# A change to a kernel

A Trainium2 kernel in raw Bass. Each change is traced through the code before it is run; then its result is given, and at the end why.

## The inputs

From the reference program:

~~~python
D_MODEL = 1024
BATCH = 1
SEQ = 256
DEPTH = 2
HEAD_DIM = 64
MOBA_HEADS = 8
MOBA_BLOCK = 256
MOBA_TOPK = 3
SB_HEADS = 8
MLA_HEADS = 8
MLA_Q_LORA = 256
MLA_KV_LORA = 128
MLA_NOPE = 64
MLA_ROPE = 32
MLA_V = 64
MLA_QK = MLA_NOPE + MLA_ROPE
ROPE_THETA = 500000.0
PARTIAL_ROT = HEAD_DIM // 4
Q_BLOCK = 128
D_FF = 2816
N_BRANCH = 3
BRANCH_W = 512
N_SUB = 3
EPS = 1e-6
MOBA_W = MOBA_HEADS * HEAD_DIM
SB_W = SB_HEADS * HEAD_DIM
SPLIT_1 = 3 * MOBA_W
SPLIT_2 = SPLIT_1 + 3 * SB_W
SPLIT_3 = SPLIT_2 + MLA_Q_LORA
SPLIT_4 = SPLIT_3 + MLA_KV_LORA
SPLIT_5 = SPLIT_4 + MLA_ROPE
N_IN = SPLIT_5 + N_BRANCH * D_MODEL
ROPE_THETA_2 = 10000.0
NORM_EPS = 1e-6
BIG = 1e9
NSA_HEADS = 8
NSA_KV_GROUPS = 2
NSA_HEADS_PER_GROUP = NSA_HEADS // NSA_KV_GROUPS
CMP_BLOCK = 32
CMP_STRIDE = 16
CMP_HIDDEN = 256
SLC_BLOCK = 64
SLC_TOPK = 16
WINDOW = 512
NSA_WIDTH = NSA_HEADS * HEAD_DIM
NSA_KV_WIDTH = NSA_KV_GROUPS * HEAD_DIM
DIFF_HEADS = 4
DIFF_QK_WIDTH = DIFF_HEADS * 2 * HEAD_DIM
def setup_inputs(seed=0):
    out = dict(first_inputs(seed))
    for name, value in second_inputs(seed + 1).items():
        if name != "x":
            out[name + "_2"] = value
    return out
def setup_inputs(seed=0):
    import zlib
    import numpy as np
    out = dict(_drawn_inputs(seed))
    spreads = {}
    factors = {'mla_q_norm': 4.281,
     'cmp_pos_k_2': 25.289,
     'cmp_k_w2_2': 2.675,
     'cmp_pos_v_2': 5.178,
     'diff_lq1_2': 4.712,
     'diff_lk1_2': 8.0,
     'diff_lq2_2': 3.483,
     'diff_lk2_2': 8.0,
     'diff_subln_2': 4.208,
     'sgu_norm_2': 8.0,
     'b_merge_2': 8.0,
     'sgu_b_2': 3.443,
     'ffn_norm_2': 2.92}
    for name, (base, spread) in spreads.items():
        noise = np.random.default_rng([zlib.crc32(name.encode()), seed]).standard_normal(out[name].shape)
        drawn = base * np.exp(spread * noise) if base else spread * noise
        out[name] = __import__('jax').numpy.asarray(drawn.astype(out[name].dtype))
    for name, factor in factors.items():
        out[name] = (out[name] * factor).astype(out[name].dtype)
    return out
~~~

## The kernel

This version passes the check below. Parts that the changes do not touch are left out, as marked.

~~~python
import math
from collections import Counter
from contextlib import ExitStack, contextmanager
import numpy as np
import concourse.bass as bass
from concourse import mybir
F32 = mybir.dt.float32
F32R = mybir.dt.float32r
I32 = mybir.dt.int32
ALU = mybir.AluOpType
ACT = mybir.ActivationFunctionType
AX = mybir.AxisListType
P = 128
S = 256
D = 1024
KD = D // P
DEPTH = 2
# ... lines 18 to 68 left out
LAYER1 = {
# ... lines 70 to 76 left out
    "bank_done": 8, "t2_ready": 27, "t_ready": 16, "tile_used": 105, "w_ready": 8, "x_ready": 9, "y_ready":
# ... lines 78 to 85 left out
    "tr_ready": 12,
# ... lines 87 to 89 left out
LAYER2 = {
    "a_ready": 11, "aux_out": 5, "aux_ready": 5, "cl_ready": 1, "cp_ready": 1, "cs_ready": 1, "ct_out": 1,
    "ct_ready": 2, "cx_ready": 1, "e_ready": 24, "fills": 32, "g_chunks": 11, "gates": 12, "gh_pre": 1,
    "gh_ready": 1, "gl_ready": 1, "gu_free": 11, "gb_ready": 11, "ga_ready": 11, "ub_ready": 11, "ua_ready": 11, "h_ready": 16, "hi_ready": 75, "hx_ready": 2,
    "lam_exp": 1, "lam_pre": 1, "lo_ready": 75, "m_free": 6, "merges": 6, "mh_ready": 2, "mix_done": 1,
    "ml_ready": 2, "o_ready": 20, "odt_ready": 4, "oh_ready": 4, "ol_ready": 1, "p_ready": 20, "pairs": 8,
    "part_ready": 4, "pj_out": 32, "pt_ready": 20, "raw_full0": 25, "raw_full1": 25, "raw_full2": 25,
# ... lines 97 to 108 stand in the diff
ADA_BESIDE_2 = {"ada_used": 4, "ada_full0": 2, "ada_full1": 2}
class Tally:
# ... lines 111 to 118 left out
    def counts(self, name):
        self.n[name] += 1
        return self.sems[name], UNIT.get(name, 1)
    def next(self, name, k=1):
        self.n[name] += k
        return self.sems[name], self.value(name, self.n[name])
# ... lines 125 to 129 left out
        before = Counter(self.n)
# ... lines 131 to 136 left out
        before = Counter(self.n)
# ... lines 138 to 146 left out
def build(nc, w, ada, xin, cin, posin, const_in, block1_in, par1_in, block2_in, norms2_in, final_in, out):
    ctx = ExitStack()
    with ctx:
# ... lines 150 to 156 left out
        hhi, hlo = hx[:, 0, :, :], hx[:, 1, :, :]
# ... lines 158 to 170 left out
        rstd = sb("rstd", [2, S])
# ... lines 172 to 176 left out
        norms2_all = sb("norms2_all", [DEPTH * 16])
        r_sums = sb("r_sums", [2, 2])
        x_sums = sb("x_sums", [2, 2])
        part = sb("part", [4])
        r_res = sb("r_res", [2])
        r_x = sb("r_x", [2])
# ... lines 183 to 196 left out
        ps = ctx.enter_context(nc.psum_tensor("ps", [P, 8, 512], F32))
# ... lines 198 to 206 left out
        def p1(layer, name, i=0, n=None):
            a, b = (layer * N_PAR1 + at for at in PAR1[name])
# ... lines 209 to 211 left out
        unit_x = set_a[:, 8:16, :].rearrange("p (t c) s -> p t (c s)", t=2)
        g_row = set_b[:, 4:8, :].rearrange("p c s -> p (c s)")
# ... lines 214 to 219 stand in the diff
        ident = c("ident")
# ... lines 221 to 227 stand in the diff
                 "rot_mla0", "rot_mla1", "rot_mla2", "rot_mla3",
                 "s_ready", "sm_ready", "e_ready", "p_ready", "t_ready", "pt_ready", "o_ready",
                 "yhi_ready", "y_ready",
                 "z_ready", "zm_ready", "l_ready", "sp_ready", "r_ready", "arg_ready", "w_ready",
                 "kr_ready", "m_free", "mh_ready", "ml_ready",
                 "aux_ready", "aux_out", "xb_ready", "cl_ready", "cs_ready", "cx_ready", "cp_ready",
# ... lines 234 to 236 left out
                 "xb32_ready", "hx_ready", "vq_ready", "odt_ready", "wt_ready"]
# ... lines 238 to 277 left out
        gate_sum = set_b[:, 0:2, :]
        up_sum = set_b[:, 2:4, :]
# ... lines 280 to 336 left out
        def _(sp):
# ... lines 338 to 406 left out
            at = DEPTH * B1_TILES + (DEPTH - 1) * B2_TILES
# ... lines 408 to 412 left out
            for i in (0, 1, 3):
                t, at = i // 2, slice(i % 2 * 512, i % 2 * 512 + 512)
# ... lines 415 to 418 left out
        def _(pe):
# ... lines 420 to 422 left out
            fresh_h = [False]
# ... lines 424 to 432 left out
            def tile():
                slot = T.n["lo_ready"] % RING
                pe.wait_ge(*T.next("lo_ready"))
                return slot
# ... lines 437 to 455 left out
                last.then_inc(*T.counts("tile_used"))
# ... lines 457 to 490 left out
                chunk(bank, slot, 1).then_inc(*T.counts("tile_used"))
# ... lines 492 to 508 left out
                last.then_inc(*T.counts("tile_used"))
# ... lines 510 to 512 left out
                    value_rows(slot, value_banks[t], t, 1).then_inc(*T.counts("tile_used" if t else "part_ready"))
# ... lines 514 to 520 left out
                last.then_inc(*T.counts("tile_used"))
# ... lines 522 to 524 left out
            def turn_rows(between=0):
                for t in range(2):
                    for c_ in range(2):
                        pe.wait_ge(*T.next("u1_ready" if (t, c_) == (1, 0) else "u_ready"))
                        for m in range(4 * c_, 4 * c_ + 4):
                            at = (m % 2) * S + t * P
# ... lines 531 to 571 left out
            def open_pair():
                k = T.n["pairs"]
                T.n["pairs"] += 1
                if k >= 1:
                    pe.wait_ge(*T.nth("y_ready", k))
# ... lines 577 to 652 left out
            def merge_branch(n, bank=6, between=lambda: None):
# ... lines 654 to 674 left out
                last.then_inc(*T.counts("tile_used"))
                if bank == 6:
# ... lines 677 to 682 stand in the diff
                                  [(hhi[:, 4 * lower + k, t * P:(t + 1) * P], hlo[:, 4 * lower + k, t * P:(t + 1) * P],
                                    whi[:, slot, k * 512:(k + 1) * 512], wlo[:, slot, k * 512:(k + 1) * 512])
                                   for k in range(4)], start=(lower == 0), stop=(lower == 1))
                pe.wait_ge(*T.next("ml_ready"))
                for c_ in range(2):
                    slot = tile()
                    rows(slot, 0, c_, 0)
                    rows(slot, 0, c_, 1).then_inc(*T.counts("tile_used"))
                pe.wait_ge(*T.next("ml_ready"))
                pe.wait_ge(*T.nth("pj_out", T.n["fills"]))
                wait_bank6()
                if gate is not None:
                    gate_row(gate)
# ... lines 696 to 702 stand in the diff
            def wide(bank, slot, k, i, first):
                mm(ps[:, bank + i, :].rearrange("p (a s) -> p a s", a=2),
                   whi[:, slot, k * 256 + i * P:k * 256 + (i + 1) * P], hx[:, :, k, :], start=first, stop=False)
            def narrow(bank, slot, k, i, end):
                return mm(ps[:, bank + i, 0:S], wlo[:, slot, k * 256 + i * P:k * 256 + (i + 1) * P], hhi[:, k, :],
                          start=False, stop=end)
            def features_fresh(bank):
                slot = tile()
                for k in range(KD):
                    pe.wait_ge(*T.next("h_ready"))
                    for i in range(2):
                        wide(bank, slot, k, i, k == 0)
# ... lines 715 to 720 stand in the diff
                for i in range(2):
                    for k in range(KD):
                        wide(bank, slot, k, i, k == 0)
                pe.wait_ge(*T.next("lo_ready"))
                for i in range(2):
# ... lines 726 to 737 stand in the diff
                pe.wait_ge(*T.next("a_ready"))
                if gate is not None:
                    gate_row(gate)
                for c_, t in ((0, 0), (1, 0), (0, 1), (1, 1)):
# ... lines 742 to 744 left out
                                        wlo[:, slot, cc * D + c_ * 512:cc * D + (c_ + 1) * 512]) for cc in range(2)],
                                      start=first, stop=end, skip=True)
# ... lines 747 to 754 stand in the diff
                    for parity in (1, 0):
                        gate_up()
                        down(parity)
                gate_up()
                down(1)
                down(0, end=True, gate=gate)
                if not more:
                    return
                keep_busy(34 if gate is not None else 18, 7)
                turn_rows(between=5 if gate is not None else 0)
                keep_busy(8, 2)
# ... lines 766 to 770 left out
            for layer in range(DEPTH):
                with T.layer(LAYER1):
# ... lines 773 to 794 left out
                    features(open_fill(), slot, width=128, chunks=1).then_inc(*T.counts("tile_used"))
# ... lines 796 to 799 left out
                    def beside_sticks(s):
                        if s == 0:
                            slot = tile()
                            bank = open_fill()
                            blocks(ps[0:96, bank, 0:S], [(whi[:, slot, k * 96:(k + 1) * 96],
                                                          wlo[:, slot, k * 96:(k + 1) * 96],
                                                          hhi[:, k, :], hlo[:, k, :]) for k in range(KD)])\
                                .then_inc(*T.counts("tile_used"))
                            weigh(moba, 6, "pt_ready")
                            wait_bank6()
                            pe.wait_ge(*T.next("sq_ready", 2))
# ... lines 811 to 817 left out
                        elif s == 2:
                            slot = tile()
                            wait_h(3)
                            for i in range(4):
# ... lines 822 to 829 left out
                                last.then_inc(*T.counts("tile_used" if i == 3 else "part_ready"))
                        elif s == 4:
# ... lines 832 to 840 left out
                            for t in range(2):
# ... lines 842 to 847 left out
                                last.then_inc(*T.counts("tile_used" if t == 1 else "part_ready"))
# ... lines 849 to 880 left out
            for layer in range(DEPTH):
                with T.layer(LAYER2):
# ... lines 883 to 890 left out
                        tokens(open_fill(), slot).then_inc(*T.counts("tile_used"))
                    slot = tile()
                    features(open_fill(), slot, width=128, chunks=1).then_inc(*T.counts("tile_used"))
# ... lines 894 to 911 left out
                            last.then_inc(*T.counts("tile_used"))
# ... lines 913 to 1001 left out
                    for i in range(2):
                        pe.wait_ge(*T.next("sq_ready"))
# ... lines 1004 to 1021 left out
                    merge_gate()
                    pe.wait_ge(*T.next("gl_ready"))
                    merge_branch(2)
# ... lines 1025 to 1031 stand in the diff
            A = nc.scalar.activation
            def split_high():
                k = T.n["hi_ready"]
                slot = k % RING
                act.wait_ge(*T.next(f"raw_full{slot}"))
                if k - (RING - 1) >= 1:
                    act.wait_ge(*T.nth("tile_used", k - (RING - 1)))
                A(whi[:, slot, :], raw[:, slot, :], ACT.Copy).then_inc(*T.counts("hi_ready"))
            def split_ahead():
                if T.n["hi_ready"] < T.n["tile_used"] + RING:
                    split_high()
            def tile_done(wait=True):
                split_ahead()
                if wait:
                    act.wait_ge(*T.next("tile_used"))
                else:
                    T.n["tile_used"] += 1
# ... lines 1049 to 1051 left out
            def take(dst, scale=1.0, rows=P):
                A(dst, taken(rows).rearrange("p (a s) -> p a s", a=2) if len(dst.shape) == 3 else taken(rows),
                  ACT.Copy, scale=scale).then_inc(*T.counts("pj_out"))
# ... lines 1055 to 1058 left out
            def take_second(dst):
                act.wait_ge(*T.nth("tile_used", T.n["tile_used"]))
# ... lines 1061 to 1064 left out
            def squares(src, n, ready, dst=None):
                for j in range(n // 2):
                    if ready:
                        act.wait_ge(*T.next(ready))
                    A((sq if dst is None else dst)[:, 2 * j:2 * j + 2, :], src[:, 2 * j:2 * j + 2, :], ACT.Square)\
                        .then_inc(*T.counts("sq_ready"))
# ... lines 1071 to 1074 left out
            def root(n=1, bank=6):
# ... lines 1076 to 1078 left out
                A(rstd[:, 0:n, :], rstd[:, 0:n, :], ACT.Exp, scale=-0.5).then_inc(*T.counts("rstd_ready"))
# ... lines 1080 to 1086 left out
            def row_root(sums, t, col, dst, ready, after=None):
                act.drain()
                if after:
                    act.wait_ge(*T.next(after))
                A(part[:, col:col + 1], sums[:, t, 1:2], ACT.Ln, bias=part[:, col:col + 1], scale=1.0 / D)
                act.drain()
                A(dst[:, t:t + 1], part[:, col:col + 1], ACT.Exp, scale=-0.5).then_inc(*ready)
            def x_square(t, c_):
                act.wait_ge(*T.next("x_ready"))
                add_square(x[:, t, side(c_)], t, c_, x_sums)
                if c_ == 0:
                    first_half(x_sums, t, 2 + t)
            def result_square(t, c_):
                add_square(ps[:, 2 * t + c_, :], t, c_, r_sums).then_inc(*T.counts("bsq_ready"))
                if c_ == 0:
                    first_half(r_sums, t, t)
            def unit_rows(order, more=True):
# ... lines 1104 to 1111 left out
                A(unit_x[:, 1, side(0)], x[:, 1, side(0)], ACT.Copy, scale=r_x[:, 1:2]).then_inc(*T.counts("u1_ready"))
            def sublayer_end(plain, order, dones, midway=None, more=True):
                if plain:
                    for i, name in enumerate(dones):
                        T.n[name] += 1
                        if i == 1 and midway:
                            midway()
                    unit_rows(order[0:3], more)
                    return
                for i, (t, c_) in enumerate(order):
                    act.wait_ge(*T.next(dones[i]))
                    result_square(t, c_)
                    if c_ == 1:
                        row_root(r_sums, t, t, r_res, T.counts("gb_rms" if t else "ga_rms"))
                    if i == 1 and midway:
                        midway()
                unit_rows(((0, 0), (0, 1), (1, 0)))
            def sublayer_begin(gain, shift=None, new_gain=True):
                if new_gain:
                    act.wait_ge(*T.next("mods_ready"))
                for m in range(KD):
                    if m % 2 == 0:
                        act.wait_ge(*T.next("tr_ready"))
                    src = ps[:, H_BANK[m // 2], m % 2 * S:(m % 2 + 1) * S]
                    if shift is None:
                        A(hhi[:, m, :], src, ACT.Copy, scale=gain[:, m:m + 1]).then_inc(*T.counts("t2_ready"))
                        continue
                    for dst in (h32, hhi) if m >= HI_BY_SCALAR else (h32,):
                        last = A(dst[:, m, :], src, ACT.Identity, scale=gain[:, m:m + 1], bias=shift[:, m:m + 1])
                    last.then_inc(*T.counts("t2_ready"))
            def pair_taken(dst, n_units):
                T.n["o_ready"] += n_units
                act.wait_ge(*T.nth("o_ready", T.n["o_ready"]))
                A(dst, ps[:, 3, 0:S], ACT.Copy).then_inc(*T.counts("yhi_ready"))
            def exps(ins, u, t0):
# ... lines 1147 to 1149 left out
                for i, (a, b) in enumerate(((0, 128), (128, 384))):
                    last = A(bufB[:, u % 2, a:b], bufA[:, u % 2, a:b], ACT.Exp, bias=nmax[:, u % 2, i:i + 1],
                             scale=-1.0, accum_out=esum[:, u % 2, i:i + 1])
                last.then_inc(*T.counts("e_ready"))
            def turned(ins, u, o0):
# ... lines 1155 to 1158 left out
                A(bufC[:, u % 2, :], ps[:, bank, 0:384], ACT.Copy).then_inc(*T.counts("pt_ready"))
# ... lines 1160 to 1206 left out
            def gate(i, columns, later):
# ... lines 1208 to 1212 left out
                for j in range(2):
                    last = A(gs[:, 2 * i + j, :], bank[:, j * S:(j + 1) * S], ACT.Identity if later else ACT.Tanh,
                             scale=0.5, bias=columns[:, j:j + 1])
# ... lines 1216 to 1238 left out
            def merged_part(half):
                act.wait_ge(*T.nth("m_free", T.n["gates"] // 2 - 1 + half))
                A(hhi[:, 4 * half:4 * half + 4, :], merged[:, 4 * half:4 * half + 4, :], ACT.Copy, scale=0.5)\
                    .then_inc(*T.counts("mh_ready"))
            def last_merge():
# ... lines 1244 to 1246 left out
                        tile_done(False)
                T.n["gates"] += 2
# ... lines 1249 to 1259 stand in the diff
            def ffn(plain, more=True):
                def gate_up():
                    tile_done()
                    if T.n["sil_ready"] >= 1:
                        act.wait_ge(*T.nth("gu_free", T.n["sil_ready"]))
                    A(gate_sum, ps[:, 4:6, S:2 * S], ACT.Copy).then_inc(*T.counts("gb_ready"))
                    split_ahead()
                    act.wait_ge(*T.next("ga_ready"))
                    A(gate_sum, gate_sum, ACT.Silu).then_inc(*T.counts("sil_ready"))
                    act.wait_ge(*T.next("tile_used"))
                    A(up_sum, ps[:, 6:8, S:2 * S], ACT.Copy).then_inc(*T.counts("ub_ready"))
                gate_up()
                gate_up()
                tile_done(False)
                with T.loop((NJ - 3) // 2, FFN_BODY):
                    for _ in range(2):
                        gate_up()
                        tile_done(False)
                gate_up()
                use_ln_exp()
                last_tile_done(more)
                T.n["tile_used"] += 1
                last_tile_done(more)
                sublayer_end(plain, ALONG, ("bank_done", "bank_done", "bank_done", "tile_used"), more=more)
# ... lines 1284 to 1304 left out
            for t, c_ in ALONG:
                A(unit_x[:, t, side(c_)], x[:, t, side(c_)], ACT.Copy, scale=r_x[:, t:t + 1])\
                    .then_inc(*T.counts("u1_ready" if (t, c_) == (1, 0) else "u_ready"))
            T.n["hi_ready"] += 1
            T.n["raw_full1"] += 1
            for layer in range(DEPTH):
                with T.layer(LAYER1):
                    sublayer_begin(modf[:, 0, 8:16], modf[:, 0, 0:8])
                    if layer == 0:
                        act.wait_ge(sems["raw_full1"], 16)
                        A(whi[:, 1, :], raw[:, 1, :], ACT.Copy).then_inc(sems["hi_ready"], 1)
# ... lines 1316 to 1340 left out
                    A(cq_raw[:, 2, :], taken()[:, 0:S], ACT.Copy).then_inc(*T.counts("pj_out"))
# ... lines 1342 to 1344 left out
                    def beside_sticks(s):
                        if s == 0:
# ... lines 1347 to 1349 left out
                            A(kr, ps[64:96, 4 + T.n["pj_out"] % 2, 0:S], ACT.Copy).then_inc(*T.counts("pj_out"))
                            for i in range(3):
                                act.wait_ge(*T.next("t2_ready"))
# ... lines 1353 to 1372 left out
                    A(sq[:, 0:2, :], cq_raw[:, 0:2, :], ACT.Square).then_inc(*T.counts("sq_ready"))
                    A(sq[:, 2, :], cq_raw[:, 2, :], ACT.Square).then_inc(*T.counts("sq_ready"))
# ... lines 1375 to 1384 left out
                    split_ahead()
                    turned(mla, 6, o0)
                    pair_taken(yhi[:, 0, 2, :], 2)
                    turned(mla, 7, o0)
                    merge_step(1, 2, 0)
# ... lines 1390 to 1396 stand in the diff
                with T.layer(LAYER2):
                    sublayer_begin(norms2_all[:, 16 * layer:16 * layer + 8], None, False)
# ... lines 1399 to 1412 left out
                    for i in range(2):
# ... lines 1414 to 1422 left out
                        act.wait_ge(*T.next("xb32_ready"))
                        A(xhi[i][:, 0:480], xb32[i], ACT.Copy).then_inc(*T.counts("hx_ready"))
                    tile_done()
                    A(gT[0:24, :], taken(24)[:, 0:S], ACT.Tanh, scale=0.5).then_inc(*T.counts("pj_out"))
                    def aux(dst, src):
                        act.wait_ge(*T.next("aux_ready"))
                        A(dst, src, ACT.Copy).then_inc(*T.counts("aux_out"))
# ... lines 1430 to 1498 left out
                    act.wait_ge(*T.next("y_ready", 8))
# ... lines 1500 to 1510 left out
                    A(rsum[:, 0, :], rsum[:, 0, :], ACT.Exp, scale=-0.5).then_inc(*T.counts("vr_ready"))
# ... lines 1512 to 1523 left out
                    A(yhi[:, 0, :, :], set_b[:, 0:4, :], ACT.Copy).then_inc(*T.counts("gh_ready"))
# ... lines 1525 to 1528 left out
                    T.n["gates"] += 12
                    merged_part(0)
# ... lines 1531 to 1538 stand in the diff
        @block.vector
        def _(v):
            T = Tally(v, sems)
            tt, ts, stt = nc.vector.tensor_tensor, nc.vector.tensor_scalar, nc.vector.scalar_tensor_tensor
            def over(ap, n, axis=1):
                shape = list(ap.shape)
                shape.insert(axis, n)
                return ap.unsqueeze(axis).broadcast_to(shape)
# ... lines 1547 to 1549 left out
            def split_low():
                slot = T.n["lo_ready"] % RING
                v.wait_ge(*T.next("hi_ready"))
                tt(wlo[:, slot, :], raw[:, slot, :], whi[:, slot, :].bitcast(F32), ALU.subtract)\
                    .then_inc(*T.counts("lo_ready"))
            def tile_done(wait=True):
                if T.n["lo_ready"] < T.n["tile_used"] + RING:
                    split_low()
                if wait:
                    v.wait_ge(*T.next("tile_used"))
                else:
                    T.n["tile_used"] += 1
            def ada_unit(out_ap):
                slot = T.n["ada_used"] % 2
                v.wait_ge(*T.next(f"ada_full{slot}"))
                nc.vector.tensor_tensor_reduce(adat[:, slot, :], adat[:, slot, :], cact[:, :], 1.0, 0.0,
                                               ALU.mult, ALU.add, out_ap).then_inc(*T.counts("ada_used"))
            def shift_scale(layer, s):
                v.drain()
                tt(modf[:, s, 0:16], modc[:, s, 0:16], p1(layer, "ada_b", 24 * s, 16), ALU.add)
                v.drain()
                stt(out=modf[:, s, 8:16], in0=modf[:, s, 8:16], scalar=1.0, in1=p1(layer, "norm_pre", 8 * s, 8),
                    op0=ALU.add, op1=ALU.mult)
                v.drain()
            def gate_of(layer, s, weight):
                v.drain()
                tt(modf[:, s, 16:24], modc[:, s, 16:24], p1(layer, "ada_b", 24 * s + 16, 8), ALU.add)
                v.drain()
                stt(out=modf[:, s, 16:24], in0=modf[:, s, 16:24], scalar=1.0, in1=p1(layer, "norm_post", 8 * s, 8),
                    op0=ALU.add, op1=ALU.mult)
                if weight != 1.0:
                    v.drain()
                    ts(modf[:, s, 16:24], modf[:, s, 16:24], weight, None, ALU.mult)
                v.drain()
# ... lines 1584 to 1587 left out
            def gated(t, c_):
                v.wait_ge(*T.next("bsq_ready"))
                tt(res[:, t, side(c_)], ps[:, 2 * t + c_, :], g_row[:, side(c_)], ALU.mult)
            def add_result(t, ready):
                v.drain()
                v.wait_ge(*T.next(ready))
                for c_ in range(2):
                    last = stt(out=x[:, t, side(c_)], in0=res[:, t, side(c_)], scalar=r_res[:, t:t + 1],
# ... lines 1596 to 1605 stand in the diff
                last = x[:, 1, side(1)]
                nc.vector.tensor_tensor_reduce(res[:, 1, side(1)], last, last, 1.0, 0.0, ALU.mult, ALU.add,
                                               x_sums[:, 1, 1:2]).then_inc(*T.counts("xsq_ready"))
            def unit_rows():
                for t, c_ in ((0, 0), (0, 1), (1, 1)):
                    if (t, c_) != (0, 1):
                        v.wait_ge(*T.next("x_rms"))
                    ts(unit_x[:, t, side(c_)], x[:, t, side(c_)], r_x[:, t:t + 1], None, ALU.mult)\
                        .then_inc(*T.counts("u_ready"))
            def take_gate():
                v.wait_ge(*T.next("grow_out"))
                nc.vector.tensor_copy(g_row, ps[:, 4:6, :].rearrange("p b s -> p (b s)"))
# ... lines 1618 to 1620 left out
            def sublayer_end(plain, order, dones, more=True):
                if not more:
                    for i, (t, c_) in enumerate(order):
                        add_plain(t, c_, dones[i])
                        if i == 2:
                            v.wait_ge(*T.next("x_rms"))
                            v.wait_ge(s_fnorm, 16)
                            final(0, 0)
                    square_last()
                    final(0, 1)
                    v.wait_ge(*T.next("x_rms"))
                    final(1, 0)
                    final(1, 1)
                    return
                if plain:
                    for i, (t, c_) in enumerate(order):
                        add_plain(t, c_, dones[i])
                else:
                    for name in dones:
                        T.n[name] += 1
                    v.drain()
                    for t, c_ in order:
                        gated(t, c_)
                        if c_:
                            add_result(t, "gb_rms" if t else "ga_rms")
                square_last()
                unit_rows()
            def sublayer_begin(gain=None):
                for m in range(KD):
                    if gain is not None:
                        if m % 2 == 0:
                            v.wait_ge(*T.next("t2_ready", 2))
                        stt(out=hlo[:, m, :], in0=ps[:, H_BANK[m // 2], m % 2 * S:(m % 2 + 1) * S],
                            scalar=gain[:, m:m + 1], in1=hhi[:, m, :].bitcast(F32), op0=ALU.mult,
                            op1=ALU.subtract).then_inc(*T.counts("h_ready"))
                        continue
                    v.wait_ge(*T.next("t2_ready"))
                    if m < HI_BY_SCALAR:
                        nc.vector.tensor_copy(hhi[:, m, :], h32[:, m, :])
                        v.drain()
# ... lines 1661 to 1666 stand in the diff
                v.nop().then_inc(*T.counts("gcol_ready"))
            def rope(plain, turned, dst, cos, sin, ready):
                v.wait_ge(*T.next(ready))
                tt(turned, turned, sin, ALU.mult)
                tt(plain, plain, cos, ALU.mult)
                v.drain()
                tt(dst, plain, turned, ALU.add).then_inc(*T.counts("rope_done"))
# ... lines 1674 to 1703 left out
            def pair_low(n, pair):
                v.wait_ge(*T.next("yhi_ready"))
                tt(ylo[:, n % 2, pair, :], ps[:, 3, 0:S],
                   yhi[:, n % 2, pair, :].bitcast(F32), ALU.subtract).then_inc(*T.counts("y_ready"))
# ... lines 1708 to 1724 left out
            def whole_taken(u, o0):
                v.wait_ge(*T.nth("o_ready", o0 + u + 1))
                nc.vector.tensor_copy(od[:, u, :], ps[:, 3, 0:S]).then_inc(*T.counts("y_ready"))
            def sticks(n, beside):
                w0 = T.n["w_ready"]
                for s in range(HEADS + 3):
# ... lines 1731 to 1742 left out
                    if 1 <= s <= HEADS:
                        u = s - 1
                        v.wait_ge(*T.next("l_ready"))
                        stt(out=bufB[:, u % 2, :], in0=bufA[:, u % 2, :], scalar=0.0, in1=bufB[:, u % 2, :],
                            op0=ALU.max, op1=ALU.add).then_inc(*T.counts("sp_ready"))
# ... lines 1748 to 1752 left out
            def merge_step(k, n, half, later=False, at=gs, bank=6):
# ... lines 1754 to 1766 left out
                else:
                    stt(out=at, in0=at, scalar=1.0, in1=branch, op0=ALU.add, op1=ALU.mult)
                    v.drain()
                    tt(m, m, at, ALU.add).then_inc(*T.counts("m_free"))
# ... lines 1771 to 1773 left out
            def merged_part(half):
                v.wait_ge(*T.next("mh_ready"))
                a, b = 4 * half, 4 * half + 4
                stt(out=hlo[:, a:b, :], in0=merged[:, a:b, :], scalar=0.5, in1=hhi[:, a:b, :].bitcast(F32),
                    op0=ALU.mult, op1=ALU.subtract)\
                    .then_inc(*T.counts("ml_ready"))
            def last_merge(beside=lambda half: None):
# ... lines 1781 to 1783 left out
                merge_step(1, 2, 1)
                merged_part(0)
# ... lines 1786 to 1799 stand in the diff
            def ffn(ada_units=0, after=lambda: None, more=True, plain=False, own_gate=None):
                chunk = [0]
                modulations = modc[:, :, :].rearrange("p a b -> p (a b)")
                def unit(i, own):
                    if own is not None:
# ... lines 1805 to 1807 left out
                def ada(step, turn=None, count=ada_units):
                    def units():
# ... lines 1810 to 1812 left out
                        at = 16 + 3 * step if ada_units == 3 else 2 * (step - 2)
                        if turn is not None:
                            at = turn * (2 * ada_units) + at
                        nc.vector.tensor_copy(modulations[:, bass.ds(at, count)], adac[:, 0:count])
                        v.drain()
                    if ada_units == 0 or (ada_units == 2 and turn is None):
                        return
                    units()
                def gate_up(own=None):
# ... lines 1822 to 1833 stand in the diff
                    parity = chunk[0] % 2
                    chunk[0] += 1
                    nc.vector.tensor_copy(yhi[:, parity, 0:2, :], a32)
                    v.drain()
# ... lines 1838 to 1843 stand in the diff
                ada(0)
                gate_up(own_gate if own_gate is None else own_gate + 3)
                tile_done(False)
                if own_gate is not None:
# ... lines 1848 to 1850 left out
                with T.loop((NJ - 3) // 2, {**FFN_BODY, **extra}) as turn:
                    for i in range(2):
                        gate_up()
# ... lines 1854 to 1858 left out
                T.n["tile_used"] += 1
# ... lines 1860 to 1862 left out
                sublayer_end(plain, ALONG, ("bank_done", "bank_done", "bank_done", "tile_used"), more)
# ... lines 1864 to 1900 left out
            for layer in range(DEPTH):
                with T.layer(LAYER1):
# ... lines 1903 to 1942 left out
                    def beside_sticks(s):
                        if s == 0:
# ... lines 1945 to 1949 left out
                            for i in range(3):
                                g = p1(layer, "q_norm", i, 1) if i < 2 else p1(layer, "kv_norm")
                                stt(out=set_a[:, 4 + i, :], in0=cq_raw[:, i, :], scalar=g, in1=rstd[:, i // 2, :],
                                    op0=ALU.mult, op1=ALU.mult).then_inc(*T.counts("t2_ready"))
                            v.drain()
                            for i in range(3):
                                v.wait_ge(*T.next("hh_ready"))
                                tt(smalllo[:, i * S:(i + 1) * S], set_a[:, 4 + i, :],
                                   smallhi[:, i * S:(i + 1) * S].bitcast(F32), ALU.subtract)\
                                    .then_inc(*T.counts("h_ready"))
# ... lines 1960 to 1993 left out
                    norms(mla, 7, None)
                    pair_low(2, 2)
# ... lines 1996 to 2002 stand in the diff
                        gate_of(layer, 2, 0.5)
                        new_gate()
                        if more:
                            shift_scale(layer + 1, 0)
                            v.nop().then_inc(sems["mods_ready"], 1)
                    ffn(ada_units=2 if more else 0, after=last_gate, own_gate=18)
            v.wait_ge(*T.next("tab_ready"))
            cos2, sin2 = tables2[:, 0, :], tables2[:, 1, :]
            for layer in range(DEPTH):
                with T.layer(LAYER2):
# ... lines 2013 to 2015 left out
                    def rope_copy(i):
# ... lines 2017 to 2021 left out
                        tt(turned, turned, scaled, ALU.add).then_inc(*T.counts("rope_done"))
# ... lines 2023 to 2037 left out
                    for kind in range(2):
# ... lines 2039 to 2044 left out
                        last.then_inc(*T.counts("xb32_ready"))
# ... lines 2046 to 2049 left out
                    for i in range(2):
# ... lines 2051 to 2053 left out
                        tt(xlo[i][:, 0:480], xb32[i], xhi[i][:, 0:480].bitcast(F32), ALU.subtract)\
                            .then_inc(*T.counts("xb_ready"))
# ... lines 2056 to 2073 left out
                    tt(l15, l15, over(cml[:, 0, :], N_CMP, 2), ALU.subtract).then_inc(*T.counts("cs_ready"))
# ... lines 2075 to 2087 left out
                    tt(l30, l30, over(c("cmask01"), HEADS), ALU.mult).then_inc(*T.counts("cp_ready"))
# ... lines 2089 to 2128 left out
                    tt(rsum[:, 0, :], esum[:, :, 0], esum[:, :, 1], ALU.add).then_inc(*T.counts("vsum_ready"))
# ... lines 2130 to 2153 left out
                    tt(set_b[:, 0:4, :], set_b[:, 0:4, :], u_act, ALU.mult).then_inc(*T.counts("gh_pre"))
# ... lines 2155 to 2157 left out
                    merge_step(2, 1, 0, at=gates_at(1, 0))
                    v.wait_ge(*T.next("gh_ready"))
                    tt(ylo[:, 0, :, :], set_b[:, 0:4, :], yhi[:, 0, :, :].bitcast(F32), ALU.subtract)\
                        .then_inc(*T.counts("gl_ready"))
                    merge_step(0, 2, 1)
                    merge_step(2, 1, 1, at=gates_at(1, 1))
                    merge_step(1, 2, 1)
                    merge_step(2, 2, 0)
                    merged_part(0)
# ... lines 2167 to 2174 stand in the diff
            g.memset(idle[:, :].bitcast(F32), 1.0).then_inc(s_idle, 1)
            g.dma_start(par1_all[:, :], par1_in).then_inc(s_load, 16)
            g.dma_start(norms2_all[:, :], norms2_in[:, 0:16 * DEPTH]).then_inc(s_load, 16)
# ... lines 2178 to 2199 left out
            g.wait_ge(sems["mix_done"], DEPTH)
# ... lines 2201 to 2257 left out
def weight_tiles(inp):
# ... lines 2259 to 2263 left out
    def ffn(wg, wu, wd):
        def down(j):
            put(slab(wd[256 * j:256 * j + 256], 0, D))
        for j in range(NJ):
            put(slab(wg, 256 * j))
            put(slab(wu, 256 * j))
            if j >= 1:
                down(j - 1)
        down(NJ - 1)
# ... lines 2273 to 2302 left out
        last = inp["mix_w_branch"][l, 2]
# ... lines 2304 to 2310 left out
    for l in range(DEPTH):
# ... lines 2312 to 2320 left out
        def gate(b, half, i):
# ... lines 2322 to 2390 left out
~~~

## The check

Each version is built for the chip and then run in the instruction-level simulator with its race detector on. The run must end, and the outputs must be finite and agree with the reference within bounds. A version can fail by a data race, a semaphore race, a deadlock, NaN or inf, wrong values, a read of memory that it has not written, or a refusal by the build. The simulator fills memory that was never written with NaN and refuses most reads of bytes that still belong to an earlier tile. The race detector takes semaphore waits and drains, with what follows from them, as order. Queue order serves between TensorE's matmuls and transposes, except in the row-tile case below; on another engine it does not order a compute instruction's write after an earlier compute instruction's read, whatever the distance. It also counts as data races, when nothing orders them, two engines on one PSUM bank and 32-partition quadrant, reads included; two matmuls from different row tiles of one tiling mode into one bank and quadrant; and two Pool instructions in which different Q7 cores both read or both write the same 16 partitions, the cores being counted from each operand's start partition. A wait on an engine's compute instruction covers its earlier compute instructions. Most reads of SBUF or PSUM bytes last written under another tensor's name are refused, padding included.

## Change 1, to the kernel above

~~~diff
--- before.py
+++ after.py
@@ -97,12 +97,14 @@
     "rope_done": 8, "rot_in0": 2, "rot_in1": 2, "rot_in2": 2, "rot_in3": 2, "rstd_ready": 2, "s_ready": 24, "sg_ready": 1, "sil_ready": 11,
     "sm_ready": 24, "sq_ready": 2, "stat_ready": 2, "bank_done": 5, "t2_ready": 16, "t_ready": 20,
     "tile_used": 75, "ug_ready": 1, "vq_ready": 1, "vr_ready": 1, "vs_ready": 1, "vsum_ready": 1, "wt_ready":
-    1, "x_ready": 6, "xb32_ready": 2, "xb_ready": 2, "y_ready": 8, "yhi_ready": 4,
-    "xsq_ready": 2,
-    "x_rms": 4,
-    "u_ready": 6,
-    "u1_ready": 2,
-    "tr_ready": 8}
+    1, "x_ready": 7, "xb32_ready": 2, "xb_ready": 2, "y_ready": 8, "yhi_ready": 4,
+    "xsq_ready": 1,
+    "x_rms": 2,
+    "u_ready": 3,
+    "u1_ready": 1,
+    "tr_ready": 8,
+    "rx_ready": 2,
+    "row_ready": 1}
 FFN_BODY = {"a_ready": 2, "g_chunks": 2, "gu_free": 2, "gb_ready": 2, "ga_ready": 2, "ub_ready": 2, "ua_ready": 2, "hi_ready": 6, "lo_ready": 6, "raw_full0": 2, "raw_full1": 2,
             "raw_full2": 2, "sil_ready": 2, "tile_used": 6}
 ADA_BESIDE_1 = {"ada_used": 6, "ada_full0": 3, "ada_full1": 3}
@@ -214,6 +216,8 @@
         h32 = merged
         HI_BY_SCALAR = 5
         H_BANK = (6, 7, 0, 1)
+        X_BANK = (0, 2, 1, 3)
+        root_row = rstd[:, 0, :]
         ACROSS = ((0, 0), (1, 0), (0, 1), (1, 1))
         ALONG = ((0, 0), (0, 1), (1, 0), (1, 1))
         final_row = adat[:, 0, :]
@@ -221,7 +225,7 @@
         stat = ps[:, 6, :].rearrange("p (c s) -> p c s", c=2)
         names = ["raw_full0", "raw_full1", "raw_full2", "hi_ready", "lo_ready", "tile_used",
                  "ada_full0", "ada_full1", "ada_used", "c_ready", "block1_over", "gt_ready", "first_used",
-                 "x_ready", "sq_ready", "bank_done", "bsq_ready", "ga_rms", "gb_rms", "xsq_ready", "x_rms", "u_ready", "u1_ready", "tr_ready",
+                 "x_ready", "sq_ready", "bank_done", "bsq_ready", "ga_rms", "gb_rms", "xsq_ready", "x_rms", "rx_ready", "row_ready", "u_ready", "u1_ready", "tr_ready",
                  "gcol_ready", "grow_out", "mods_ready", "stat_ready", "t2_ready", "hh_ready", "h_ready",
                  "sil_ready", "gu_free", "a_ready", "gb_ready", "ga_ready", "ub_ready", "ua_ready",
                  "pj_out", "rope_done", "rot_in0", "rot_in1", "rot_in2", "rot_in3", "rot_kr",
@@ -677,6 +681,19 @@
                     free6[0] = ("m_free", T.n["merges"])
             def wait_pairs():
                 pe.wait_ge(*T.nth("y_ready", T.n["pairs"]))
+            def turn_x(c_):
+                pe.wait_ge(*T.next("x_ready", 2))
+                for t in range(2):
+                    for m in range(4 * c_, 4 * c_ + 4):
+                        at = (m % 2) * S + t * P
+                        last = nc.tensor.transpose(ps[:, X_BANK[m // 2], at:at + P], x[:, t, m * P:(m + 1) * P], ident)
+                        if t and m % 2:
+                            last.then_inc(*T.counts("tr_ready"))
+            def turn_roots():
+                pe.wait_ge(*T.next("rx_ready", 2))
+                for t in range(2):
+                    last = nc.tensor.transpose(ps[:, 0, t * P:(t + 1) * P], r_x[:, t:t + 1].broadcast_to([P, P]), ident)
+                last.then_inc(*T.counts("row_ready"))
             def output_projection(gate=None):
                 def rows(slot, lower, c, t):
                     return blocks(ps[:, 2 * t + c, :],
@@ -696,7 +713,11 @@
                 for c_ in range(2):
                     slot = tile()
                     rows(slot, 1, c_, 0).then_inc(*T.counts("bank_done"))
+                    if c_ and gate is None:
+                        turn_x(0)
                     rows(slot, 1, c_, 1).then_inc(*T.counts("tile_used"))
+                if gate is None:
+                    return
                 keep_busy(34 if gate is not None else 17, 7)
                 turn_rows(between=5 if gate is not None else 0)
                 keep_busy(8, 2)
@@ -715,6 +736,17 @@
                         last = narrow(bank, slot, k, i, k == KD - 1)
                 fresh_h[0] = False
                 return last
+            def features_of_x(bank):
+                slot = tile()
+                for k in range(KD):
+                    if k == 2:
+                        turn_x(1)
+                    pe.wait_ge(*T.next("h_ready"))
+                    for i in range(2):
+                        wide(bank, slot, k, i, k == 0)
+                        last = narrow(bank, slot, k, i, k == KD - 1)
+                fresh_h[0] = False
+                return last
             def features_wide(bank):
                 slot = T.n["lo_ready"] % RING
                 pe.wait_ge(*T.nth("hi_ready", T.n["lo_ready"] + 1))
@@ -726,12 +758,16 @@
                     for k in range(KD):
                         last = narrow(bank, slot, k, i, k == KD - 1)
                 return last
-            def gate_up():
+            def gate_up(of_x=False):
                 n = T.n["g_chunks"]
                 T.n["g_chunks"] += 1
                 for bank, summed in ((4, "ga_ready"), (6, "ua_ready")):
                     if n >= 1:
                         pe.wait_ge(*T.nth(summed, n))
+                    if of_x and fresh_h[0]:
+                        features_of_x(bank).then_inc(*T.counts("tile_used"))
+                        turn_roots()
+                        continue
                     (features_fresh if fresh_h[0] else features_wide)(bank).then_inc(*T.counts("tile_used"))
             def down(parity, first=False, end=False, gate=None):
                 slot = tile()
@@ -747,8 +783,8 @@
                         if end and not (t and c_):
                             last.then_inc(*T.counts("bank_done"))
                 last.then_inc(*T.counts("tile_used"))
-            def ffn(gate=None, more=True):
-                gate_up()
+            def ffn(gate=None, more=True, of_x=False):
+                gate_up(of_x)
                 gate_up()
                 down(0, first=True)
                 with T.loop((NJ - 3) // 2, FFN_BODY):
@@ -1025,7 +1061,7 @@
                     merge_branch(2, 4)
                     output_projection()
                     fresh_h[0] = True
-                    ffn(more=layer < DEPTH - 1)
+                    ffn(more=layer < DEPTH - 1, of_x=True)
         @block.scalar
         def _(act):
             T = Tally(act, sems)
@@ -1249,11 +1285,33 @@
                 merged_part(0)
                 tile_done(False)
                 merged_part(1)
-            def output_projection(plain):
+            def output_projection():
                 tile_done(False)
                 tile_done(False)
                 split_ahead()
-                sublayer_end(plain, ACROSS, ("bank_done", "tile_used", "bank_done", "tile_used"), split_ahead)
+                sublayer_end(False, ACROSS, ("bank_done", "tile_used", "bank_done", "tile_used"), split_ahead)
+            def pieces_of_x(c_, gain):
+                for m in range(4 * c_, 4 * c_ + 4):
+                    if m % 2 == 0:
+                        act.wait_ge(*T.next("tr_ready"))
+                    A(hhi[:, m, :], ps[:, X_BANK[m // 2], m % 2 * S:(m % 2 + 1) * S], ACT.Copy, scale=gain[:, m:m + 1])\
+                        .then_inc(*T.counts("t2_ready"))
+            def output_projection_and_h(gain):
+                tile_done(False)
+                tile_done(False)
+                split_ahead()
+                T.n["bank_done"] += 2
+                x_square(0, 0)
+                T.n["tile_used"] += 1
+                split_ahead()
+                x_square(1, 0)
+                pieces_of_x(0, gain)
+                x_square(0, 1)
+                x_square(1, 1)
+                T.n["tile_used"] += 1
+                pieces_of_x(1, gain)
+                for t in range(2):
+                    row_root(x_sums, t, 2 + t, r_x, T.counts("rx_ready"))
             def last_tile_done(more):
                 if more:
                     split_ahead()
@@ -1390,7 +1448,7 @@
                     pair_taken(yhi[:, 0, 3, :], 2)
                     last_merge()
                     use_ln_exp()
-                    output_projection(False)
+                    output_projection()
                     sublayer_begin(modf[:, 2, 8:16], modf[:, 2, 0:8])
                     ffn(False)
             for layer in range(DEPTH):
@@ -1531,8 +1589,7 @@
                     tile_done(False)
                     merged_part(1)
                     use_ln_exp()
-                    output_projection(True)
-                    sublayer_begin(norms2_all[:, 16 * layer + 8:16 * layer + 16], None, False)
+                    output_projection_and_h(norms2_all[:, 16 * layer + 8:16 * layer + 16])
                     ffn(True, layer < DEPTH - 1)
             act.wait_ge(s_final, 3)
             act.dma_start(out[:, 1, side(0)], res[:, 1, side(0)]).then_inc(s_out, 16)
@@ -1596,10 +1653,10 @@
                                in1=x[:, t, side(c_)], op0=ALU.mult, op1=ALU.add)
                     if (t, c_) != (1, 1):
                         last.then_inc(*T.counts("x_ready"))
-            def add_plain(t, c_, done):
+            def add_plain(t, c_, done, signal_last=False):
                 v.wait_ge(*T.next(done))
                 last = tt(x[:, t, side(c_)], x[:, t, side(c_)], ps[:, 2 * t + c_, :], ALU.add)
-                if (t, c_) != (1, 1):
+                if (t, c_) != (1, 1) or signal_last:
                     last.then_inc(*T.counts("x_ready"))
             def square_last():
                 v.drain()
@@ -1661,6 +1718,12 @@
                     tt(hlo[:, m, :], h32[:, m, :], hhi[:, m, :].bitcast(F32), ALU.subtract)\
                         .then_inc(*T.counts("h_ready"))
                 split_low()
+            def lows_of_x(pair, gain):
+                v.wait_ge(*T.next("t2_ready", 2))
+                for m in (2 * pair, 2 * pair + 1):
+                    stt(out=hlo[:, m, :], in0=ps[:, X_BANK[m // 2], m % 2 * S:(m % 2 + 1) * S],
+                        scalar=gain[:, m:m + 1], in1=hhi[:, m, :].bitcast(F32), op0=ALU.mult,
+                        op1=ALU.subtract).then_inc(*T.counts("h_ready"))
             def new_gain():
                 v.nop().then_inc(*T.counts("mods_ready"))
             def new_gate():
@@ -1786,14 +1849,29 @@
                 merge_step(2, 2, 1, at=last_gates)
                 merged_part(1)
                 beside(1)
-            def output_projection(plain, after=lambda: None):
+            def output_projection(after):
                 after()
                 tile_done(False)
                 tile_done(False)
-                if not plain:
-                    take_gate()
+                take_gate()
                 split_low()
-                sublayer_end(plain, ACROSS, ("bank_done", "tile_used", "bank_done", "tile_used"))
+                sublayer_end(False, ACROSS, ("bank_done", "tile_used", "bank_done", "tile_used"))
+            def output_projection_and_h(gain):
+                tile_done(False)
+                tile_done(False)
+                split_low()
+                add_plain(0, 0, "bank_done")
+                add_plain(1, 0, "tile_used")
+                add_plain(0, 1, "bank_done")
+                lows_of_x(0, gain)
+                add_plain(1, 1, "tile_used", True)
+                for pair in range(1, 4):
+                    lows_of_x(pair, gain)
+                split_low()
+            def take_roots():
+                v.wait_ge(*T.next("row_ready"))
+                nc.vector.tensor_copy(root_row, ps[:, 0, 0:S])
+                v.drain()
             def last_tile_done(more):
                 if more:
                     split_low()
@@ -1822,12 +1900,19 @@
                     v.drain()
                     tile_done(False)
                     v.wait_ge(*T.next("gb_ready"))
-                    tt(gate_sum, gate_sum, ps[:, 4:6, 0:S], ALU.add).then_inc(*T.counts("ga_ready"))
+                    last = tt(gate_sum, gate_sum, ps[:, 4:6, 0:S], ALU.add)
+                    if plain:
+                        v.drain()
+                        last = tt(gate_sum, gate_sum, over(root_row, 2), ALU.mult)
+                    last.then_inc(*T.counts("ga_ready"))
                     unit(0, own)
                     tile_done(False)
                     v.wait_ge(*T.next("ub_ready"))
                     tt(up_sum, up_sum, ps[:, 6:8, 0:S], ALU.add).then_inc(*T.counts("ua_ready"))
                     v.drain()
+                    if plain:
+                        tt(up_sum, up_sum, over(root_row, 2), ALU.mult)
+                        v.drain()
                     v.wait_ge(*T.next("sil_ready"))
                     tt(a32, gate_sum, up_sum, ALU.mult).then_inc(*T.counts("gu_free"))
                     v.drain()
@@ -1838,6 +1923,8 @@
                     tt(ylo[:, parity, 0:2, :], a32, yhi[:, parity, 0:2, :].bitcast(F32), ALU.subtract)\
                         .then_inc(*T.counts("a_ready"))
                     unit(1, own)
+                if plain:
+                    take_roots()
                 gate_up(own_gate)
                 if own_gate is not None:
                     unit(2, own_gate)
@@ -1996,7 +2083,7 @@
                     merge_step(1, 2, 0)
                     pair_low(2, 3)
                     last_merge(lambda half: last_modulation(16 + half))
-                    output_projection(False, lambda: (gate_of(layer, 1, 1.0), new_gate(), shift_scale(layer, 2), new_gain()))
+                    output_projection(lambda: (gate_of(layer, 1, 1.0), new_gate(), shift_scale(layer, 2), new_gain()))
                     sublayer_begin()
                     more = layer < DEPTH - 1
                     def last_gate():
@@ -2167,8 +2254,7 @@
                     merge_step(2, 2, 1, at=late, bank=4)
                     merged_part(1)
                     v.nop().then_inc(*T.counts("mix_done"))
-                    output_projection(True)
-                    sublayer_begin(norms2_all[:, 16 * layer + 8:16 * layer + 16])
+                    output_projection_and_h(norms2_all[:, 16 * layer + 8:16 * layer + 16])
                     ffn(more=layer < DEPTH - 1, plain=True)
         @block.gpsimd
         def _(g):
~~~

### Trace

1. Hunks in order.
- LAYER2: `x_ready` 6→7, `xsq_ready` 2→1, `x_rms` 4→2, `u_ready` 6→3, `u1_ready` 2→1; new `rx_ready` 2 and `row_ready` 1.
- `X_BANK = (0, 2, 1, 3)`; `root_row` is a view of `rstd[:, 0, :]`; two semaphore names.
- TensorE: `turn_x`, `turn_roots`; `turn_x(0)` inside `output_projection`, early return when `gate is None`; `features_of_x`; `of_x` through `gate_up` and `ffn`.
- ScalarE: `pieces_of_x`, `output_projection_and_h`; plain branch dropped from `output_projection`.
- VectorE: `signal_last`, `lows_of_x`, `output_projection_and_h`, `take_roots`, two multiplies by `root_row` in `gate_up`.

2. Arithmetic. Previously h = x·r·gain was fed to the gate and up products. Now h = x·gain, and both sums are multiplied by r per token before Silu and before the product. r is constant over the contraction, so it commutes. `gate_sum` is [P, 2, S], with tokens on the free axis, and `over(root_row, 2)` is [P, 2, S]. Transposing `r_x[:, t:t+1].broadcast_to([P, P])` puts r of token t·128+j into column j of every partition; t = 0, 1 fill `ps[:, 0, 0:256]`. Shapes and values agree. The stride-0 input is a read, and all columns lie in the same partition; the output is fp32 to PSUM.

3. Counts per LAYER2. Projection: `add_plain` now signals 4 `x_ready`; ffn signals 3; total 7. ScalarE takes 4 in `x_square` and 3 in `unit_rows(order[0:3])`. TensorE takes 2 + 2 and skips the ffn's 3; the layer constant carries it to 7, though the body of `T.layer` is left out. The projection's values are the first four of the layer, so base+2 means (0,0),(1,0) and base+4 means all four. `tr_ready`: `if t and m % 2` gives 2 per `turn_x`, 4 in all, plus 4 from `turn_rows` = 8. `t2_ready` 8+8, `h_ready` 8+8, `bank_done` 2+3. `square_last` and `unit_rows` now run once: 1, 2, 3, 1. `row_root` twice gives `rx_ready` 2. All agree.

4. Weight ring (three `raw_full` slots). Let U be `tile_used` at entry, assuming the steady lead. ScalarE: two `tile_done(False)` and `split_ahead` bring `hi_ready` to U+5, needing `tile_used` U+2. Then `x_square(0, 0)` precedes the split of tile U+6, which needs `tile_used` U+3. VectorE likewise reaches `lo_ready` U+5 before its first add and U+6 at its final `split_low()`. The fourth projection tile needs only U+4. Does the later split starve anything? Tile U+6 is the up tile, used after `features_of_x`; no.

5. Possible cycle, followed by hand. TensorE finishes c_=0 (bank 0 `bank_done`, bank 2 `tile_used` U+3), then bank 1 (`bank_done`), then `turn_x(0)` waits for base+2. VectorE: add (0,0) on `bank_done`, add (1,0) on U+3: both are already signalled. TensorE turns, then runs the last `rows` to U+4. VectorE adds (0,1), then `lows_of_x(0)` waits for two `t2_ready`; ScalarE supplies them after `x_square(1, 0)` and `tr_ready`. VectorE then adds (1,1) on U+4 and signals base+4. TensorE passes k=0,1 with h 1 and 2, and `turn_x(1)` waits for base+4. No step needs a later one of its own waiter, so this closes without a cycle.

6. Is h overwritten while the projection still reads it? `rows` reads `hhi[:, 4 * lower + k, ...]` and `hlo`. During the last `rows(slot, 1, 1, 1)` only chunks 4..7 are read. `pieces_of_x(0)` writes hhi 0..3, and `lows_of_x(0)` and `lows_of_x(1)` write hlo 0..3. Their last readers, lower=0, precede `turn_x(0)` on TensorE and are covered by the `tr_ready` wait. Chunks 4..7 are written only after `tr_ready` from `turn_x(1)`, which follows that `rows`. Closed.

7. PSUM banks. `turn_x(0)` writes banks 0 and 2, whose adds are (0,0) and (1,0): exactly base+2. `turn_x(1)` writes banks 1 and 3, whose adds are (0,1) and (1,1): base+4. Had the order been 0,1,2,3, bank 1 would have been open; it is not. ScalarE reads a pair's bank after both t halves, and VectorE reads the same bank after two `t2_ready`, so they never share it. While ScalarE reads bank 0, TensorE is at bank 2 or 3. The PSUM page of the Trainium skill warns that a first matmul clears its bank's bits; banks 0 and 2 have finished accumulating at `turn_x(0)`, and gate accumulation is in 4 and 5 during `turn_x(1)`.

8. Bank 0 again: `turn_roots` follows all eight `h_ready` waits, so both readers of pair 0 are past. `take_roots` reads it after `row_ready`; `down` writes it after `pe.wait_ge(*T.next("a_ready"))`, which VectorE raises later than the copy. Banks 6 and 7 for up: the removed `turn_rows` waits ordered them before; now `h_ready` covers earlier VectorE reads and, through `t2_ready`, earlier ScalarE reads. Bank 4: VectorE's last merge reads precede `ml_ready`, which TensorE awaited.

9. Root statistics. `x_square(1, 1)` replaces `square_last`; it writes `x_sums[:, 1, 1:2]` through `add_square`, which already serves (1,1) in `result_square`. Its scratch output is in left-out lines. `row_root` drains before reading and between Ln and Exp; `part[:, 2 + t]` comes from `first_half` at c_=0. Previous readers of `r_x` are ordered through `u_ready`, `tr_ready` and `h_ready`. The next writer of `r_x`, at the ffn's end, has waited on `ga_ready`, which follows `take_roots` and so the TensorE read. The later VectorE `square_last` write to `x_sums` follows `row_ready`, hence the ScalarE reads.

10. `root_row` lifetime. `rstd` is written by ScalarE's `root`, among others, in the mixing part; VectorE has waited on many later ScalarE increments before `tensor_copy`, and drains separate its own old accesses. The copy is followed by `v.drain()`. No printed `root` call falls inside ffn. The next layer's write by ScalarE's `root` follows ScalarE waits on `x_ready` raised after the last multiply.

11. `x` is newly read by TensorE. The next writes, ffn's `add_plain`, wait on `bank_done`, raised by TensorE after `turn_x`. Writes before are covered by `x_ready`. Closed.

12. In-place multiplies. Gate: add, `v.drain()`, multiply, then `ga_ready` on the multiply; ScalarE's Silu waits for it, and TensorE's bank-4 reuse is covered too. Up: `ua_ready` on the add frees bank 6, then drain, multiply, drain. The next ScalarE write of either sum waits on `gu_free`. `plain` is true only in the second block, so the first block is unchanged.

13. `take_roots` before the first `gate_up`: does it block `turn_roots`? `turn_roots` needs `rx_ready`, from ScalarE after `pieces_of_x(1)`, which needs only `tr_ready`. VectorE has already finished its lows. No cycle.

14. Weighing. No fault was met in the printed lines. The riskiest new access is the early overwrite of hhi/hlo while the projection runs; it is closed by `4 * lower + k` with the `tr_ready` wait after lower=0. Residual doubt is the unseen scratch of `add_square` and the unseen body of `T.layer`. The forecast is that the version passes.

Verdict before the run: it passes the check (chance of passing: 88 in 100).

### Result

The version passed the check. It also gave the right result on a Trainium2 chip.

## Why change 1 passed

A near version failed with a data race:

~~~text
PsumBankConflict: PSUM bank conflict (core 0): DVE READ(ps) and the earlier PE WRITE(ps) both use PSUM bank 2, partitions 0-31, and nothing orders them: the earlier instruction is PE instruction #9848 and engine DVE is only synchronized with PE instructions through #9832.
Prior Instruction I-9470 :  PE Matmult out=[dt.float32@ps_set+1280:[[4096, 128], [1, 128]]] in=[dt.float32@const_set:[[579, 128], [1, 128]], dt.float32@x_set+384:[[2048, 128], [1, 128]]] start_tensor_calc=True stop_tensor_calc=True is_transpose=True tile_size=(128, 128) tile_position=(0, 0) 
[cut]
~~~

From that version to this one:

~~~diff
--- before.py
+++ after.py
@@ -683,6 +683,6 @@
                 pe.wait_ge(*T.nth("y_ready", T.n["pairs"]))
             def turn_x(c_):
+                pe.wait_ge(*T.next("x_ready", 2))
                 for t in range(2):
-                    pe.wait_ge(*T.next("x_ready"))
                     for m in range(4 * c_, 4 * c_ + 4):
                         at = (m % 2) * S + t * P
~~~

The tightest place is bank 2. `X_BANK = (0, 2, 1, 3)` sends the chunk pair 2, 3 to bank 2, and `add_plain(1, 0, "tile_used")` still has to read that bank as `ps[:, 2 * t + c_, :]`. `turn_x(0)` writes banks 0 and 2 for both values of t, so the first half t = 0 already overwrites part of bank 2. The line that keeps this right is `pe.wait_ge(*T.next("x_ready", 2))` ahead of the loops: both adds, (0, 0) and (1, 0), have then finished.

The near version waited for one `x_ready` inside `for t in range(2)`. With t = 0 only add (0, 0) was covered, yet transposes for m = 2, 3 went to bank 2. The message names that pair: a DVE read of `ps` and a PE transpose reading `x_set+384`, both in bank 2, unordered. Element 384 is column 3 · 128 of t = 0, so m = 3, and m = 3 uses bank 2.

The deciding rule is in the message and in the Trainium skill's PSUM page: two engines on one bank and quadrant need an order, reads included. The page reports such collisions on trn2 as errors with wrong data; the near version on a chip is not run.

The trace in hindsight. The forecast was right. Step 7 decided it: "whose adds are (0,0) and (1,0): exactly base+2" is the condition the near version lacked, and step 3 had already counted 2 + 2 waits for TensorE. Recounted, 4 + 3 `x_ready`, 4 + 4 `tr_ready`, 8 + 8 `t2_ready` and `h_ready`, and 2 + 3 `bank_done` agree with the table. Steps 3 and 9 rested partly on left-out lines, the body of `T.layer` and the scratch of `add_square`; step 4 assumed the steady lead of the ring. The pass settles these three for the check, and the right result on the chip is given separately.

To carry over. When transposes reuse PSUM banks that another engine is still draining, list for each loop trip every bank written and check that the wait before that trip covers the last reader of each, not only of the data being transposed.
